# A change to a kernel

A Trainium2 kernel in Tile. Each change is traced through the code before it is run; then its result is given, and at the end why.

## The inputs

From the reference program:

~~~python
D_MODEL = 2048
BATCH = 1
SEQ = 512
DEPTH = 2
EPS = 1e-6
Q_BLOCK = 128
NEG_INF = -1e30
FORCE = 1e9
NSA_HEADS = 16
NSA_GROUPS = 2
NSA_HPG = NSA_HEADS // NSA_GROUPS
NSA_DK = 64
NSA_DV = 64
NSA_CMP_HID = 64
CMP_LEN = 32
CMP_STRIDE = 16
SLC_LEN = 64
SLC_TOPK = 16
WINDOW = 512
MLA_HEADS = 8
Q_LORA = 512
KV_LORA = 512
QK_NOPE = 128
QK_ROPE = 64
V_HEAD = 128
ROPE_THETA = 10000.0
RWKV_HEAD = 64
RWKV_HEADS = D_MODEL // RWKV_HEAD
DECAY_LORA = 96
A_LORA = 96
LNX_EPS = 64e-5
NSA_Q_W = NSA_HEADS * NSA_DK
NSA_KV_W = 6 * NSA_GROUPS * NSA_DK
NSA_G_W = 3 * NSA_HEADS
NSA_Z_W = NSA_HEADS * NSA_DV
MLA_QA_W = Q_LORA
MLA_KVA_W = KV_LORA + QK_ROPE
MLA_Z_W = MLA_HEADS * V_HEAD
IN0_SIZES = (NSA_Q_W, NSA_KV_W, NSA_G_W, NSA_Z_W, MLA_QA_W, MLA_KVA_W, MLA_Z_W)
IN0_W = NSA_Q_W + NSA_KV_W + NSA_G_W + NSA_Z_W + MLA_QA_W + MLA_KVA_W + MLA_Z_W
MIX0_W = NSA_HEADS * NSA_DV + MLA_HEADS * V_HEAD
kernel_name = "nsa_mla_rwkv7_adaln_hybrid"
~~~

The reference program's inputs, by name, type and shape:

~~~text
x: float32 [1, 512, 2048]
c: float32 [1, 2048]
norm_g: float32 [2, 2048]
ada_w: float32 [2, 2048, 6144]
ada_b: float32 [2, 6144]
final_g: float32 [2048]
a_w_in: float32 [1, 2048, 4976]
a_w_out: float32 [1, 2048, 2048]
nsa_pe_k: float32 [1, 32, 64]
nsa_w1_k: float32 [1, 32, 64, 64]
nsa_b1_k: float32 [1, 64]
nsa_w2_k: float32 [1, 64, 64]
nsa_pe_v: float32 [1, 32, 64]
nsa_w1_v: float32 [1, 32, 64, 64]
nsa_b1_v: float32 [1, 64]
nsa_w2_v: float32 [1, 64, 64]
mla_qa_g: float32 [1, 512]
mla_w_qb: float32 [1, 512, 1536]
mla_kva_g: float32 [1, 512]
mla_w_kvb: float32 [1, 512, 2048]
r_mu: float32 [1, 6, 2048]
r_w_r: float32 [1, 2048, 2048]
r_w_k: float32 [1, 2048, 2048]
r_w_v: float32 [1, 2048, 2048]
r_w_z: float32 [1, 2048, 2048]
r_w_o: float32 [1, 2048, 2048]
r_w0: float32 [1, 2048]
r_w1: float32 [1, 2048, 96]
r_w2: float32 [1, 96, 2048]
r_a0: float32 [1, 2048]
r_a1: float32 [1, 2048, 96]
r_a2: float32 [1, 96, 2048]
r_k_k: float32 [1, 2048]
r_k_a: float32 [1, 2048]
r_r_k: float32 [1, 2048]
r_lnx_g: float32 [1, 2048]
r_lnx_b: float32 [1, 2048]
~~~

## The kernel

This version passes the check below. Parts that the changes do not touch are left out, as marked.

~~~python
import math
from contextlib import ExitStack
import concourse.bass as bass
import concourse.tile as tile
from concourse import mybir
from concourse._compat import with_exitstack
F32 = mybir.dt.float32
R32 = mybir.dt.float32r
BF16 = mybir.dt.bfloat16
AF = mybir.ActivationFunctionType
ALU = mybir.AluOpType
AX = mybir.AxisListType
PSUM = bass.MemoryType.PSUM
DRAM = bass.MemoryType.DRAM
P = 128
D = 2048
S = 512
KT = D // P
EPS = 1e-6
NEG = -1e30
VEC = {}
_n = 0
# ... lines 23 to 27 left out
NVEC = _n
C_ID, C_ONE, C_BD, C_CEN = 0, 128, 256, 384
NCA = 512
A_DIST, A_CMP, A_ROW = 0, 512, 640
NC0 = 644
M_MM, M_CQ, M_SQ, M_CK, M_SK = 0, 512, 1024, 1536, 2048
NCM = 2560
B_GM, B_AM, B_SCAN = 0, 128, 192
NC1 = 704
@with_exitstack
def _trunk(ctx, tc, d, out, stop=None):
    nc = tc.nc
    def pool(**k):
        return tc.tile_pool(reuse_waits="tile", **k)
    cp = ctx.enter_context(pool(name="cp", bufs=1))
    dr = ctx.enter_context(tc.tile_pool(name="dr", bufs=1, space=DRAM))
    vec = cp.tile([P, NVEC], F32, name="vec")
    nc.sync.dma_start(vec, d["vec"])
    ca = cp.tile([P, C_BD], F32, name="ca")
    nc.sync.dma_start(ca, d["ca"][:, :C_BD])
    ident, ones = ca[:, C_ID:C_ID + P], ca[:, C_ONE:C_ONE + P]
    bdr = cp.tile([P, 2 * P], R32, name="bdr")
    with pool(name="cin", bufs=1) as cin:
        bdt = cin.tile([P, 2 * P], F32, name="bdt")
# ... lines 52 to 54 left out
    epst = cp.tile([P, 2], F32, name="epst")
    nc.vector.memset(epst[:, 0:1], EPS)
    nc.vector.memset(epst[:, 1:2], 64e-5)
    zero = cp.tile([P, 1], F32, name="zero")
    nc.vector.memset(zero, 0.0)
    mod = cp.tile([P, 2, 48], F32, name="mod")
    gs = cp.tile([P, 2, KT], F32, name="gs")
    def v_(name, i=0, n=1):
        o = VEC[name] + i
        return vec[:, o:o + n]
    def f32(ap):
        return ap.bitcast(F32)
    def split(hi, lo, src):
        nc.scalar.activation(hi, src, AF.Copy)
        nc.vector.tensor_tensor(lo, src, f32(hi), op=ALU.subtract)
    wraw = ctx.enter_context(pool(name="wraw", bufs=2))
    whl = ctx.enter_context(pool(name="whl", bufs=3))
    wcount = [0]
    def uid():
        wcount[0] += 1
        return wcount[0]
    def wload(src, kt, f, whole=0):
        u = uid()
        raw = wraw.tile([P, 1024], F32, tag="raw", name=f"raw{u}")
        hi = whl.tile([P, 1024], R32, tag="wh", name=f"wh{u}")
        lo = whl.tile([P, 1024], R32, tag="wl", name=f"wl{u}")
        n = kt * f
        nc.sync.dma_start(raw[:, :n], src)
        split(hi[:, whole:n], lo[:, whole:n], raw[:, whole:n])
        if whole:
            return hi, lo, raw
        v = lambda t: t[:, :n].rearrange("p (k f) -> p k f", f=f)
        return v(hi), v(lo)
    def bdmm(ps, mat, hi, lo):
        nc.tensor.matmul(ps, mat, hi, start=True, stop=False)
        nc.tensor.matmul(ps, mat, lo, start=False, stop=True)
    def mm3(ps, ah, al, bh, bl, start, stop_):
        nc.tensor.matmul(ps, ah, bh, start=start, stop=False)
        nc.tensor.matmul(ps, al, bh, start=False, stop=False)
        nc.tensor.matmul(ps, ah, bl, start=False, stop=stop_)
    def project(ps, src, xh, xl, kts=KT, f=P):
        step = max(1, 1024 // f)
        for k0 in range(0, kts, step):
            n = min(step, kts - k0)
            wh, wl = wload(src[:, k0 * f:(k0 + n) * f], n, f)
            for k in range(n):
                kk = k0 + k
                mm3(ps, wh[:, k, :], wl[:, k, :], xh[kk], xl[kk], kk == 0, kk == kts - 1)
    class Tiles:
        def __init__(self, src, xh, xl, ps, n=2, total=KT, first=True):
            self.a, self.ps, self.n, self.total, self.first, self.done = (src, xh, xl), ps, n, total, first, {}
        def __getitem__(self, p):
            src, xh, xl = self.a
            if p not in self.done:
                lead = p == 0 and self.first or p == self.total - self.n
                js = range(p, p + self.n) if lead else [p]
                pss = [self.ps(j) for j in js]
                for k0 in range(0, KT, 8):
# ... lines 113 to 117 left out
                self.done.update(zip(js, pss))
            return self.done.pop(p)
    class Ada:
        def __init__(self, bufs, n=1024, i0=0, i1=D, where=None):
            self.stack = ExitStack()
            self.n, self.i0, self.i1 = n, i0, i1
            self.pool = where or self.stack.enter_context(pool(name=f"ada{uid()}", bufs=bufs, side="right"))
            self.bufs = bufs
            self.sc = self.pool.tile([P, i1 - i0], F32, tag="adac", name=f"sc{uid()}", bufs=1)
            nc.sync.dma_start(self.sc, d["c"][i0:i1].partition_broadcast(P))
            for o in range(0, i1 - i0, n):
                hs = self.sc[:, o:o + n]
                th = self.tile()
                nc.scalar.activation(th, hs, AF.Tanh, scale=0.5)
                nc.vector.scalar_tensor_tensor(hs, th, 1.0, hs, op0=ALU.add, op1=ALU.mult)
        def tile(self):
            return self.pool.tile([P, self.n], F32, tag="adaw", name=f"adaw{uid()}", bufs=self.bufs)
        def col(self, layer, j):
            m = mod[:, layer, j:j + 1]
            for i in range(self.i0, self.i1, self.n):
                w = self.tile()
                nc.sync.dma_start(w, d["ada"][layer, j][:, i:i + self.n])
                nc.vector.tensor_tensor_reduce(w, w, self.sc[:, i - self.i0:i - self.i0 + self.n], 0.5,
                                               v_("ada_b", layer * 48 + j) if i == 0 else m,
                                               op0=ALU.mult, op1=ALU.add, accum_out=m)
        def scale_shift(self, layer, kt):
            self.col(layer, kt)
            self.col(layer, KT + kt)
            gain(layer, kt)
    def gain(layer, kt):
        nc.vector.scalar_tensor_tensor(gs[:, layer, kt:kt + 1], mod[:, layer, KT + kt:KT + kt + 1], 1.0,
                                       v_("norm_g", layer * KT + kt), op0=ALU.add, op1=ALU.mult)
    def rstd_of(pool, ps, n, eps, name):
        rs = pool.tile([P, S], F32, tag="rsr", bufs=1, name=f"rs_{name}")
        nc.scalar.activation(rs, ps, AF.Sqrt, bias=eps, scale=1.0 / n)
        nc.vector.reciprocal(rs, rs)
        return rs
    x1d = dr.tile([KT, P, S], F32, name="x1d")
    yd = dr.tile([KT, P, S], F32, name="yd")
    latd = dr.tile([8, P, S], F32, name="latd")
    szd = dr.tile([8, P, S], F32, name="szd")
    rsd = dr.tile([2, P, S], F32, name="rsd")
    kped = dr.tile([P, S], F32, name="kped")
    H = ExitStack()
    c0p = H.enter_context(pool(name="c0p", bufs=1, side="right"))
    c0 = c0p.tile([P, NC0], F32, name="c0")
    hp = H.enter_context(pool(name="hp", bufs=1, side="right"))
    hh = [hp.tile([P, S], R32, name=f"hh{k}") for k in range(KT)]
    hl = [hp.tile([P, S], R32, name=f"hl{k}") for k in range(KT)]
    ssl = [hp.tile([P, S], F32, name=f"ssl{i}") for i in range(2)]
    ada = Ada(6)
    with ExitStack() as st0:
        xp = st0.enter_context(pool(name="xp", bufs=1))
        tp = st0.enter_context(pool(name="tp", bufs=2))
        xt = [xp.tile([P, S], F32, name=f"xt{k}") for k in range(KT)]
        for k in range(KT):
            nc.sync.dma_start(xt[k], d["x"][k])
        with pool(name="pss0", bufs=1, space=PSUM) as pss:
            ss = pss.tile([P, S], F32, name="ss0")
            for k in range(KT):
                sq = tp.tile([P, S], F32, tag="t", name=f"sq{k}")
                nc.scalar.activation(sq, xt[k], AF.Square)
                nc.tensor.matmul(ss, ones, sq, start=k == 0, stop=k == KT - 1)
            rs = rstd_of(tp, ss, D, epst[:, 0:1], "x0")
        psk = st0.enter_context(pool(name="psk", bufs=1, space=PSUM))
        acc = [psk.tile([P, S], F32, name=f"acc{j}") for j in range(8)]
        for k in range(KT):
            ada.scale_shift(0, k)
            t = tp.tile([P, S], F32, tag="t", name=f"t{k}")
            nc.gpsimd.tensor_tensor(t, xt[k], rs, op=ALU.mult)
            h = tp.tile([P, S], F32, tag="h", name=f"h{k}")
            nc.scalar.activation(h, t, AF.Identity, bias=mod[:, 0, k:k + 1], scale=gs[:, 0, k:k + 1])
            split(hh[k], hl[k], h)
            wh, wl = wload(d["win_a"][k], 1, 1024)
# ... lines 192 to 195 left out
        for j in range(8):
            t = tp.tile([P, S], F32, tag="t", name=f"lt{j}")
            if j % 2:
                nc.vector.tensor_copy(t, acc[j])
            else:
                nc.scalar.activation(t, acc[j], AF.Copy)
            nc.sync.dma_start(latd[j], t)
            sq = tp.tile([P, S], F32, tag="h", name=f"sql{j}") if j % 4 else ssl[j // 4]
            nc.scalar.activation(sq, t, AF.Square)
            if j % 4:
                nc.vector.tensor_tensor(ssl[j // 4], ssl[j // 4], sq, op=ALU.add)
    ada.stack.close()
    with ExitStack() as L0:
        pp = L0.enter_context(pool(name="pp", bufs=2, space=PSUM))
# ... lines 210 to 213 left out
        PIECES = (([(0, 0, 2), (1, 1, 1)],), ([(0, 2, 2), (1, 2, 2)], [(2, 2, 2), (3, 3, 1)]))
        def scores_exp(ps, bias, n, scale, pt, sums):
            mn = at.tile([P, 1], F32, tag="mn", name=f"mn{uid()}", bufs=6)
            nc.vector.tensor_tensor_reduce(pt, ps, bias, -scale, 3e38, op0=ALU.add, op1=ALU.min, accum_out=mn)
            nc.scalar.activation(pt, pt, AF.Exp, bias=mn, scale=-1.0, accum_out=sums)
        def pv(o, piece, blocks, vh, vl, first, last, nm):
            ncol = sum(n for _, _, n in piece) * P
            pt = ppt.tile([P, S], F32, tag="pt", name=f"pt_{nm}")
# ... lines 222 to 226 left out
            th = at.tile([P, S], R32, tag="pth", bufs=3, name=f"pth_{nm}")
            tl = at.tile([P, S], R32, tag="ptl", bufs=3, name=f"ptl_{nm}")
# ... lines 229 to 239 left out
        with ExitStack() as ns:
            n1 = ns.enter_context(pool(name="n1", bufs=1))
            V = [n1.tile([P, 4, 2, 2, 64], R32, name=f"V{i}") for i in range(2)]
            gt = n1.tile([P, 4, 48], F32, name="gt")
            vc_h = n1.tile([P, 2, P], R32, name="vc_h")
            KC = 32 + 1024
            Kh = [n1.tile([P, KC], R32, name=f"Kh{g}") for g in range(2)]
            Kl = [n1.tile([P, KC], R32, name=f"Kl{g}") for g in range(2)]
            with pool(name="n3", bufs=1) as n3:
                for tb2 in range(2):
                    pst = [pp.tile([P, S], F32, tag="pj", name=f"pst{tb2}{u}") for u in range(2)]
# ... lines 251 to 266 left out
                for i in range(2):
                    ps = pp.tile([P, S], F32, tag="pj", name=f"ps_k{i}")
                    project(ps, d["win_b"][11 + i], hh, hl)
                    pk = ps.rearrange("p (j t) -> p j t", t=P)
                    for g in range(2):
# ... lines 272 to 275 left out
                        nc.scalar.activation(kv(Kh[g])[og], pk[gr], AF.Copy)
                        nc.vector.tensor_tensor(kv(Kl[g])[gr], pk[gr], f32(kv(Kh[g]))[gr], op=ALU.subtract)
                        nc.vector.tensor_tensor(kv(Kl[g])[og], pk[gr], f32(kv(Kh[g]))[gr], op=ALU.subtract)
                w2 = n3.tile([P, 2, 64], F32, name="w2")
                nc.sync.dma_start(w2, d["cw2"])
                pe = n3.tile([P, 2, 32], F32, name="pe")
                nc.sync.dma_start(pe, d["cpe"])
                for i in range(2):
                    ps = pp.tile([P, S], F32, tag="pj", name=f"ps_c{i}")
                    project(ps, d["win_b"][9 + i], hh, hl)
                    raw = n3.tile([P, S], F32, tag="craw", name=f"craw{i}")
                    nc.scalar.activation(raw, ps, AF.Copy)
                    w1 = n3.tile([P, 32, 64], F32, tag="cw1", name=f"cw1{i}")
                    nc.sync.dma_start(w1, d["cw1"][i])
                    im = n3.tile([P, 32, 31], F32, tag="cim", name=f"cim{i}")
                    rv = raw.rearrange("p (m b) -> p b m", b=16)
                    for a in range(2):
                        nc.vector.tensor_tensor(im[:, 16 * a:16 * a + 16], rv[:, :, a:a + 31],
                                                pe[:, i, 16 * a:16 * a + 16][:, :, None].to_broadcast([P, 16, 31]), op=ALU.add)
                    hid = n3.tile([P, 31], F32, tag="chid", name=f"chid{i}")
                    tnh = n3.tile([P, 31], F32, tag="ctnh", name=f"ctnh{i}")
                    ph = psc.tile([P, S], F32, tag="sc", name=f"ph{i}")
                    for l in range(32):
                        for g in range(2):
                            gr = slice(64 * g, 64 * g + 64)
                            nc.tensor.matmul(ph[gr, :31], w1[gr, l], im[gr, l], start=l == 0, stop=l == 31)
                    nc.scalar.activation(hid, ph[:, :31], AF.Identity, bias=v_("b1_k" if i == 0 else "b1_v"))
                    nc.scalar.activation(tnh, hid, AF.Tanh, scale=0.5)
                    nc.vector.scalar_tensor_tensor(hid, tnh, 1.0, hid, op0=ALU.add, op1=ALU.mult)
                    nc.vector.tensor_scalar(hid, hid, 0.5, None, op0=ALU.mult)
                    pc = psc.tile([P, S], F32, tag="sc", name=f"pc{i}")
                    if i == 0:
# ... lines 308 to 310 left out
                        for g in range(2):
# ... lines 312 to 316 left out
                            nc.scalar.activation(Kh[g][og, :31], pc[gr, :31], AF.Copy)
                            nc.vector.tensor_tensor(Kl[g][gr, :31], pc[gr, :31], f32(Kh[g])[gr, :31], op=ALU.subtract)
                            nc.vector.tensor_tensor(Kl[g][og, :31], pc[gr, :31], f32(Kh[g])[gr, :31], op=ALU.subtract)
                    else:
                        pc2 = psc.tile([P, S], F32, tag="sc", name="pc2")
                        pcg = (pc, pc2)
                        for g in range(2):
                            gr = slice(64 * g, 64 * g + 64)
                            nc.tensor.matmul(pcg[g][:31, :64], hid[gr], w2[gr, 1], start=True, stop=True)
                        nc.vector.tensor_copy(vc_h[:96], zero[:96, :, None].to_broadcast([96, 2, P]))
                        for g in range(2):
                            nc.scalar.activation(vc_h[0:31, g, :64], pcg[g][:31, :64], AF.Copy)
                            nc.scalar.activation(vc_h[64:95, g, :64], pcg[g][:31, :64], AF.Copy)
                            nc.vector.tensor_tensor(vc_h[32:63, g, :64], pcg[g][:31, :64], f32(vc_h)[0:31, g, :64], op=ALU.subtract)
            n2 = ns.enter_context(pool(name="n2", bufs=1))
            def nsa_proj(hpair):
                g = hpair // 4
                ps = pp.tile([P, S], F32, tag="pj", name=f"ps_q{hpair}")
                project(ps, d["win_b"][13 + hpair], hh, hl)
                qs_ = []
                for u in range(2):
                    gr = slice(64 * u, 64 * u + 64)
                    og = slice(64 - 64 * u, 128 - 64 * u)
                    q = n2.tile([P, S], R32, tag=f"qst{u}", name=f"qst{hpair}{u}", bufs=2)
                    nc.scalar.activation(q[gr], ps[gr], AF.Copy)
                    nc.vector.tensor_tensor(q[og], ps[gr], f32(q)[gr], op=ALU.subtract)
                    qs_.append(q)
                ps = pp.tile([P, S], F32, tag="pj", name=f"ps_nz{hpair}")
                project(ps, d["win_b"][21 + hpair], hh, hl)
                tz = n2.tile([P, S], F32, tag="tz", name=f"tz{hpair}")
                nc.scalar.activation(tz, ps, AF.Tanh, scale=0.5)
                szs = []
                for u in range(2):
                    gr = slice(64 * u, 64 * u + 64)
                    sz = n2.tile([64, S], F32, tag=f"nsz{u}", bufs=2, name=f"nsz{hpair}{u}")
                    nc.vector.scalar_tensor_tensor(sz, tz[gr], 1.0, ps[gr], op0=ALU.add, op1=ALU.mult)
                    szs.append(sz)
                return qs_, szs
            def nsa_attn(hpair, qs_, szs):
                g = hpair // 4
                y = at.tile([P, S], F32, tag="y", bufs=1, name=f"yn{hpair}")
                for u in range(2):
# ... lines 359 to 362 left out
                    bias = n2.tile([P, S + P], F32, tag="bias", name=f"bias{head}", bufs=2)
                    nc.gpsimd.tensor_scalar(bias, c0[:, A_DIST:A_DIST + S + P], slope, 1.0, op0=ALU.mult, op1=ALU.mult)
                    o = po.tile([P, S], F32, tag="o", name=f"o{nm}")
                    pc = psc.tile([P, S], F32, tag="sc", name=f"sc_c{nm}")
# ... lines 367 to 370 left out
                    cs = at.tile([P, 4, 32], F32, tag="cs", name=f"cs{nm}")
                    cm = at.tile([P, 4, 4], F32, tag="cm", name=f"cm{nm}")
                    nc.vector.tensor_tensor(cs.rearrange("p b n -> p (b n)"), pc[:, :P], bias[:, S:], op=ALU.add)
                    nc.vector.tensor_reduce(cm[:, 0], cs, axis=AX.X, op=ALU.max)
                    nc.vector.tensor_tensor(cs, cs, cm[:, 0][:, :, None].to_broadcast([P, 4, 32]), op=ALU.subtract)
                    nc.scalar.activation(cs, cs, AF.Exp, scale=0.125)
                    nc.vector.tensor_reduce(cm[:, 1], cs, axis=AX.X, op=ALU.add)
                    nc.vector.reciprocal(cm[:, 2], cm[:, 1])
                    nc.vector.tensor_tensor(cm[:, 3], cm[:, 2], gt[:, :, 3 * head], op=ALU.mult)
                    pcm = at.tile([P, 4, 3, 32], F32, tag="pcm", bufs=1, name=f"pcm{nm}")
                    for r in range(3):
                        nc.gpsimd.tensor_tensor(pcm[:, :, r], cs, cm[:, 3][:, :, None].to_broadcast([P, 4, 32]), op=ALU.mult)
                    ptc = ppt.tile([P, S], F32, tag="pt", name=f"ptc{nm}")
                    for qb in range(4):
                        nc.tensor.transpose(ptc[:96, qb * P:(qb + 1) * P], pcm[:, qb].rearrange("p r n -> p (r n)"), ident)
                    pch = at.tile([96, S], R32, tag="pch", bufs=1, name=f"pch{nm}")
                    nc.scalar.activation(pch, ptc[:96], AF.Copy)
                    nc.vector.tensor_tensor(pch[64:96], ptc[64:96], f32(pch)[64:96], op=ALU.subtract)
                    nc.tensor.matmul(o, vc_h[:96, g], pch, start=True, stop=False)
                    for qbp in range(2):
                        sums = at.tile([P, 4], F32, tag="sums4", name=f"sums{nm}{qbp}", bufs=4)
                        pb = {}
                        for i in range(2):
# ... lines 394 to 396 left out
                            for b in range(2):
                                ps = psc.tile([P, S], F32, tag="sc", name=f"sc{nm}{qb}{b}")
# ... lines 399 to 401 left out
                                pt = at.tile([P, S], F32, tag="p", name=f"p{nm}{qb}{b}", bufs=8)
                                scores_exp(ps[:, :n], bias[:, S - n:S], n, 0.125, pt[:, :n], sums[:, 2 * i + b:2 * i + b + 1])
                                pb[i, b] = pt
                        rec = at.tile([P, 2, 2], F32, tag="rec4", name=f"rec{nm}{qbp}", bufs=4)
                        nc.vector.reciprocal(rec.rearrange("p i b -> p (i b)"), sums)
                        nc.vector.tensor_tensor(rec, rec, gt[:, 2 * qbp:2 * qbp + 2, 3 * head + 1:3 * head + 3], op=ALU.mult)
                        for b in range(2):
# ... lines 409 to 412 left out
                            for ip, piece in enumerate(PIECES[qbp]):
                                pv(o, piece, lambda j, q_: pb[q_ % 2, b][:, j * P:(j + 1) * P],
                                   lambda j: V[b][:, j, g].rearrange("p a d -> p (a d)"), None,
                                   False, qbp == 1 and b == 1 and ip == 1, f"{nm}{qbp}{b}{ip}")
                    ol = at.tile([64, S], F32, tag="ol", name=f"ol{nm}", bufs=1)
                    nc.scalar.activation(ol, o[64:], AF.Copy)
                    nc.vector.tensor_tensor(ol, o[:64], ol, op=ALU.add)
                    nc.vector.tensor_tensor(y[64 * u:64 * u + 64], ol, szs[u], op=ALU.mult)
                nc.sync.dma_start(yd[hpair], y)
            def gate_mla(head):
                if head == 8:
                    ps = pp.tile([P, S], F32, tag="pj", name="ps_kpe")
                    project(ps, d["win_b"][0], hh, hl)
                    kpe = n2.tile([P, S], F32, tag="sz", bufs=2, name="kpe")
                    nc.scalar.activation(kpe, ps, AF.Copy)
                    nc.sync.dma_start(kped, kpe)
                    return
                ps = pp.tile([P, S], F32, tag="pj", name=f"ps_z{head}")
                project(ps, d["win_b"][1 + head], hh, hl)
                sz = n2.tile([P, S], F32, tag="sz", bufs=2, name=f"sz{head}")
                nc.scalar.activation(sz, ps, AF.Tanh, scale=0.5)
                nc.vector.scalar_tensor_tensor(sz, sz, 1.0, ps, op0=ALU.add, op1=ALU.mult)
                nc.sync.dma_start(szd[head], sz)
            SCHED = ((8, 0, 1), (2,), (3,), (4,), (5,), (6,), (7,), ())
            pend = nsa_proj(0)
            for i in range(2):
                ss = po.tile([P, S], F32, tag="o", name=f"ssl{i}")
                nc.tensor.matmul(ss, ones, ssl[i], start=True, stop=True)
                nc.sync.dma_start(rsd[i], rstd_of(n2, ss, 512, epst[:, 0:1], f"l{i}"))
            for hpair in range(8):
# ... lines 443 to 446 left out
                if hpair % 4 == 0:
                    ad1 = Ada(2, 512, 256 * hpair, 256 * hpair + 1024, where=n2)
                for j in range(8 * (hpair % 4), 8 * (hpair % 4) + 8):
                    ad1.col(1, j)
                for head in SCHED[hpair]:
                    gate_mla(head)
        H.close()
        ada = Ada(3)
        NH = ExitStack()
        nhp = NH.enter_context(pool(name="nhp", bufs=1, side="right"))
        nh = [nhp.tile([P, S], R32, name=f"nh{j}") for j in range(8)]
        nl = [nhp.tile([P, S], R32, name=f"nl{j}") for j in range(8)]
        for i in (1, 0):
            rs = nhp.tile([P, S], F32, tag="rsl", name=f"rsl{i}")
            nc.sync.dma_start(rs, rsd[i])
            for j in range(4 * i, 4 * i + 4):
                lt = nhp.tile([P, S], F32, tag="lat", name=f"lat{j}", bufs=3)
                nc.sync.dma_start(lt, latd[j])
                nc.vector.scalar_tensor_tensor(lt, lt, v_(("qa_g", "kva_g")[i], j % 4), rs, op0=ALU.mult, op1=ALU.mult)
                split(nh[j], nl[j], lt)
        with ExitStack() as ml:
            m1 = ml.enter_context(pool(name="m1", bufs=1))
            m2 = ml.enter_context(pool(name="m2", bufs=1))
            cm_ = m1.tile([P, NCM], F32, name="cm_")
            nc.sync.dma_start(cm_, d["cm"])
            ps = at.tile([P, S], F32, tag="p", bufs=8, name="kpe_in")
            nc.sync.dma_start(ps, kped)
            kr = at.tile([P, S], F32, tag="p", bufs=8, name="kr")
            kr2 = at.tile([P, S], F32, tag="p", bufs=8, name="kr2")
            nc.vector.tensor_tensor(kr[:64], ps[:64], cm_[:64, M_CK:M_CK + S], op=ALU.mult)
            nc.vector.tensor_tensor(kr2[:64], ps[64:], cm_[64:, M_SK:M_SK + S], op=ALU.mult)
            nc.vector.tensor_tensor(kr[:64], kr[:64], kr2[:64], op=ALU.add)
            krh = [m1.tile([P, S], R32, name=f"krh{i}") for i in range(2)]
            krl = [m1.tile([P, S], R32, name=f"krl{i}") for i in range(2)]
            for i in range(2):
                nc.vector.tensor_copy(krh[i], zero.to_broadcast([P, S]))
                nc.vector.tensor_copy(krl[i], zero.to_broadcast([P, S]))
                for s_ in range(2):
# ... lines 485 to 487 left out
                    full = at.tile([P, S], F32, tag="p", bufs=8, name=f"kfull{i}{s_}")
                    nc.scalar.activation(full[o:o + 32], src, AF.Copy)
                    nc.vector.tensor_tensor(krl[i][o:o + 32], full[o:o + 32], f32(krh[i])[o:o + 32], op=ALU.subtract)
            scale = 192 ** -0.5
            def pair(hpair):
                wh, wl = wload(d["wkvb_v"][hpair], 4, 256)
                vh = m2.tile([P, 4, 256], R32, tag="vh", bufs=2, name=f"vh{hpair}")
                vl = m2.tile([P, 4, 256], R32, tag="vl", bufs=2, name=f"vl{hpair}")
                for tb in range(0, 4, 2):
                    ps = pp.tile([P, S], F32, tag="pj", name=f"ps_v{hpair}{tb}")
# ... lines 498 to 504 left out
                ps = pp.tile([P, S], F32, tag="pj", name=f"ps_qr{hpair}")
                project(ps, d["wqb"][8 + hpair], nh, nl, kts=4)
                t1 = m2.tile([P, S], F32, tag="qr1", name=f"qr1{hpair}")
                t2 = m2.tile([P, S], F32, tag="qr2", name=f"qr2{hpair}")
                nc.vector.tensor_tensor(t1, ps, cm_[:, M_CQ:M_CQ + S], op=ALU.mult)
                nc.vector.tensor_tensor(t2[:64], ps[64:], cm_[64:, M_SQ:M_SQ + S], op=ALU.mult)
                nc.vector.tensor_tensor(t2[64:], ps[:64], cm_[:64, M_SQ:M_SQ + S], op=ALU.mult)
                nc.vector.tensor_tensor(t1, t1, t2, op=ALU.add)
                qrh = m2.tile([P, S], R32, tag="qrh", bufs=2, name=f"qrh{hpair}")
                qrl = m2.tile([P, S], R32, tag="qrl", bufs=2, name=f"qrl{hpair}")
                split(qrh, qrl, t1)
                return vh, vl, qrh, qrl
            def proj(head):
                nm = f"m{head}"
                qk = []
                for w_, xs, c_ in (("q", 0, "wqb"), ("k", 4, "wkvb_k")):
                    ps = pp.tile([P, S], F32, tag="pj", name=f"ps_{w_}{nm}")
                    project(ps, d[c_][head], nh[xs:xs + 4], nl[xs:xs + 4], kts=4)
                    a = m2.tile([P, S], R32, tag=f"{w_}h", name=f"{w_}h{nm}", bufs=3)
                    b = m2.tile([P, S], R32, tag=f"{w_}l", name=f"{w_}l{nm}", bufs=3)
                    split(a, b, ps)
                    qk.append((a, b))
                sz = m2.tile([P, S], F32, tag="sz", name=f"sz{nm}", bufs=2)
                nc.sync.dma_start(sz, szd[head])
                return qk, sz
            def attend(head, vh, vl, qrh, qrl, qk, sz):
                u, nm = head % 2, f"m{head}"
                (qh, ql), (kh, kl) = qk
                o = po.tile([P, S], F32, tag="o", name=f"o{nm}")
                first = True
                for qbp in range(2):
                    sums = at.tile([P, 2], F32, tag="sums", name=f"sums{nm}{qbp}", bufs=4)
                    pb = []
                    for i in range(2):
# ... lines 539 to 541 left out
                        ps = psc.tile([P, S], F32, tag="sc", name=f"sc{nm}{qb}")
                        mm3(ps[:, :n], qh[:, qs], ql[:, qs], kh[:, :n], kl[:, :n], True, False)
                        mm3(ps[:, :n], qrh[:, qs], qrl[:, qs], krh[u][:, :n], krl[u][:, :n], False, True)
                        pt = at.tile([P, S], F32, tag="p", name=f"p{nm}{qb}", bufs=8)
# ... lines 546 to 548 left out
                    rec = at.tile([P, 2], F32, tag="rec", name=f"rec{nm}{qbp}", bufs=4)
# ... lines 550 to 559 left out
                y = at.tile([P, S], F32, tag="y", bufs=1, name=f"y{nm}")
                nc.vector.tensor_tensor(y, o, sz, op=ALU.mult)
                nc.sync.dma_start(yd[8 + head], y)
                for k in range(2):
                    ada.col(0, 2 * KT + 2 * head + k)
            nxt = pair(0), [proj(0)]
            for hp in range(4):
# ... lines 567 to 571 left out
                while run:
                    run = [g for g in run if next(g, 0) is None]
        NH.close()
    X1 = ExitStack()
    x1p = X1.enter_context(pool(name="x1p", bufs=1, side="right"))
    x1 = [x1p.tile([P, S], F32, name=f"x1_{k}") for k in range(KT)]
    with ExitStack() as so:
        yp = so.enter_context(pool(name="yp", bufs=1))
        y2 = so.enter_context(pool(name="y2", bufs=3))
        pw = so.enter_context(pool(name="pw", bufs=4, space=PSUM))
        ssq = x1p.tile([P, S], F32, name="ssq")
        yh, yl = [], []
        for k in range(KT):
            t = y2.tile([P, S], F32, tag="yl_", name=f"yld{k}")
            nc.sync.dma_start(t, yd[k])
            a = yp.tile([P, S], R32, name=f"yh{k}")
            b = yp.tile([P, S], R32, name=f"yl{k}")
# ... lines 589 to 591 left out
        ot_ = Tiles(d["wout"], yh, yl, lambda j: pw.tile([P, S], F32, tag="pw", name=f"pw{j}"))
        for j in range(KT):
            xr = y2.tile([P, S], F32, tag="xr", name=f"xr{j}")
            nc.sync.dma_start(xr, d["x"][j])
            ps = ot_[j]
            nc.vector.scalar_tensor_tensor(x1[j], ps, mod[:, 0, 2 * KT + j:2 * KT + j + 1], xr, op0=ALU.mult, op1=ALU.add)
            nc.sync.dma_start(x1d[j], x1[j])
            sq = y2.tile([P, S], F32, tag="sq", name=f"sq1_{j}")
            nc.scalar.activation(sq if j else ssq, x1[j], AF.Square)
            if j:
                (nc.gpsimd if j < KT - 1 else nc.vector).tensor_tensor(ssq, ssq, sq, op=ALU.add)
            gain(1, j)
    if stop == "x1":
        for k in range(KT):
            nc.sync.dma_start(out[k], x1[k])
        X1.close()
        ada.stack.close()
        return
    CE = math.exp(-0.5)
    NP, NC_, C = KT, 8, 64
    scr = lambda n, *shape: dr.tile(list(shape), F32, name=n)
# ... lines 613 to 618 left out
    unu, unt = scr("unu", 4, P, 1024), scr("unt", 4, 64, 1024)
    c1p = ctx.enter_context(pool(name="c1p", bufs=1))
    c1 = c1p.tile([P, NC1], F32, name="c1")
    nc.sync.dma_start(c1, d["c1"])
    gm, am, smask = c1[:, B_GM:B_GM + P], c1[:, B_AM:B_AM + C], c1[:, B_SCAN:B_SCAN + S]
    omu = c1p.tile([P, 96], F32, name="omu")
    nc.vector.tensor_scalar(omu, v_("mu", 0, 96), -1.0, 1.0, op0=ALU.mult, op1=ALU.add)
    nw0 = c1p.tile([P, 32], F32, name="nw0")
    nc.vector.tensor_scalar(nw0, v_("w0", 0, 32), -1.0, None, op0=ALU.mult)
    oka = c1p.tile([P, 16], F32, name="oka")
    nc.vector.tensor_scalar(oka, v_("k_a", 0, 16), -1.0, 1.0, op0=ALU.mult, op1=ALU.add)
    dm = c1p.tile([P, NP, NC_], F32, name="dm")
    xv = ctx.enter_context(pool(name="xv", bufs=16))
    bp = ctx.enter_context(pool(name="bp2", bufs=2))
    def mix(i, k, h, eng, hi=None, lo=None):
        t = bp.tile([P, S], F32, tag="mx", name=f"mx{i}_{k}")
        m = i * KT + k
        if eng == "pool":
            nc.gpsimd.tensor_scalar(t, h[:, 1:], omu[:, m:m + 1], 1.0, op0=ALU.mult, op1=ALU.mult)
        else:
            nc.scalar.activation(t, h[:, 1:], AF.Identity, scale=omu[:, m:m + 1])
        nc.vector.scalar_tensor_tensor(t, h[:, :S], v_("mu", m), t, op0=ALU.mult, op1=ALU.add)
        if hi is not None:
            split(hi, lo, t)
        return t
    def sigmoid(t):
        nc.scalar.activation(t, t, AF.Ln, bias=1.0)
        nc.scalar.activation(t, t, AF.Exp, scale=-1.0)
    def xtile(n):
        return (xv.tile([P, S], R32, tag="xh", name=f"xh{n}"), xv.tile([P, S], R32, tag="xl", name=f"xl{n}"))
    def htile(n):
        h = bp.tile([P, S + 1], F32, tag="hin", name=f"hin{n}")
        nc.vector.memset(h[:, 0:1], 0.0)
        return h
    def version(i):
        his, los = [], []
        for k in range(KT):
            hi, lo = xtile(f"{i}_{k}")
            h = htile(f"{i}_{k}")
            nc.sync.dma_start(h[:, 1:], hd[k])
            mix(i, k, h, "act", hi, lo)
            his.append(hi)
            los.append(lo)
        return his, los
    with ExitStack() as kp:
        lp = kp.enter_context(pool(name="lp", bufs=1))
# ... lines 665 to 668 left out
        pss = pa.tile([P, S], F32, tag="pa", name="pss1")
        nc.tensor.matmul(pss, ones, ssq, start=True, stop=True)
        rs = rstd_of(bp, pss, D, epst[:, 0:1], "x1")
        plo = [pl.tile([P, S], F32, tag="pl", name=f"ps_lora{i}") for i in range(2)]
        acck = [pj.tile([P, S], F32, tag="pj", name=f"ps_k1_{j}") for j in range(2)]
        acck += [pi.tile([P, S], F32, tag="pi", name=f"ps_k1_{j}") for j in (2, 3)]
        xk = ([], [])
        with pool(name="sp", bufs=2) as sp:
            for k in range(KT):
                h = sp.tile([P, S + 1], F32, tag="h", name=f"hn{k}", bufs=3)
                nc.gpsimd.memset(h[:, 0:1], 0.0)
                t = sp.tile([P, S], F32, tag="t", name=f"t1_{k}")
                nc.gpsimd.tensor_tensor(t, x1[k], rs, op=ALU.mult)
                nc.scalar.activation(h[:, 1:], t, AF.Identity, bias=mod[:, 1, k:k + 1], scale=gs[:, 1, k:k + 1])
                nc.sync.dma_start(hd[k], h[:, 1:])
                nc.gpsimd.tensor_tensor(t, h[:, :S], h[:, 1:], op=ALU.subtract)
                mix1 = lambda i: (sp.tile([P, S], F32, tag="m", name=f"m{i}_{k}", bufs=3), v_("mu", i * KT + k))
                wh, wl, raw = wload(d["win_k"][k], 1, 704, whole=192)
                hi, lo = xtile(f"2_{k}")
                x, mu = mix1(2)
                nc.vector.scalar_tensor_tensor(x, t, mu, h[:, 1:], op0=ALU.mult, op1=ALU.add)
                split(hi, lo, x)
                xk[0].append(hi)
# ... lines 692 to 695 left out
                for i, o in ((1, 0), (4, 96)):
                    x, mu = mix1(i)
                    nc.vector.scalar_tensor_tensor(x, t, mu, h[:, 1:], op0=ALU.mult, op1=ALU.add)
                    nc.tensor.matmul(plo[o // 96][:96], raw[:, o:o + 96], x, start=k == 0, stop=k == KT - 1)
        X1.close()
        ada.stack.close()
        lora = []
        for i in range(2):
            t = lp.tile([96, S], F32, tag="lt", name=f"lt{i}")
            nc.scalar.activation(t, plo[i][:96], AF.Copy if i else AF.Tanh)
            hi = lp.tile([96, S], R32, name=f"lh{i}")
            lo = lp.tile([96, S], R32, name=f"ll{i}")
# ... lines 708 to 711 left out
        u4 = lp.tile([P, 4, NC_, C], F32, name="u4")
        nc.gpsimd.memset(u4, 0.0)
        def blocks(g, h, b, b2):
            o = 64 * h + 32 * b
            return atd[g, o:o + 32, :, :, 32 * b2:32 * b2 + 32].rearrange("s r c t -> s (r c) t")
        def inverse(g):
            U = kw.tile([P, 32, 32], F32, tag="U", name=f"U{g}", bufs=1)
# ... lines 719 to 723 left out
            tmp = kw.tile([P, 16 * 16], F32, tag="Ut", name=f"Ut{g}", bufs=1)
            for s_ in range(1, 31):
                n = 31 - s_
                tv = tmp[:, :s_ * n].rearrange("p (a b) -> p a b", b=n)
                nc.gpsimd.tensor_tensor(tv, U[:, :s_, s_:s_ + 1].to_broadcast([P, s_, n]),
                                        U[:, s_:s_ + 1, s_ + 1:].to_broadcast([P, s_, n]), op=ALU.mult)
                nc.gpsimd.tensor_tensor(U[:, :s_, s_ + 1:], U[:, :s_, s_ + 1:], tv, op=ALU.add)
            return U
        def store(g, U):
            T = kw.tile([64, 32, 32], F32, tag="v1", name=f"T{g}", bufs=1)
            nc.gpsimd.tensor_copy(T, U[:64].rearrange("p s t -> p t s"))
            nc.gpsimd.dma_start(unu[g], U.rearrange("p s t -> p (s t)"))
            nc.gpsimd.dma_start(unt[g], T.rearrange("p s t -> p (s t)"))
        def inverse2(g):
            t11, t12, v1 = (kw.tile([P, 32, 32], F32, tag=n, name=f"inv2{n}_{g}", bufs=1) for n in ("t11", "t12", "v1"))
# ... lines 739 to 747 left out
            for h in range(2):
                lo, hi = slice(64 * h, 64 * h + 32), slice(64 * h + 32, 64 * h + 64)
                for q in range(2):
                    qs = slice(16 * q, 16 * q + 16)
                    pv1 = pi.tile([P, 16, 32], F32, tag="pi", name=f"pv1_{g}{h}{q}")
# ... lines 753 to 755 left out
                for q in range(2):
                    qs = slice(16 * q, 16 * q + 16)
                    pu = pi.tile([P, 16, 32], F32, tag="pi", name=f"pu_{g}{h}{q}")
# ... lines 759 to 762 left out
        kt = Tiles(d["rwk"], *xk, lambda p: pj.tile([P, S], F32, tag="pj", name=f"ps_k1_{p + 4}"), total=NP - 4, first=False)
        l2 = []
        T_ = lambda n, p, shape=(P, S), **k: kw.tile(list(shape), F32, tag=n, name=f"{n}{p}", **k)
        c3 = lambda ap: ap.rearrange("p (c t) -> p c t", t=C)
        def keys(p):
            vp = lambda n: v_(n, p)
            if p % 2 == 0:
                l2.clear()
                for n_ in ("rw2", "ra2"):
                    raw = lp.tile([96, 256], F32, tag="l2raw", name=f"l2raw{n_}{p}")
                    nc.sync.dma_start(raw, d[n_][:, p * P:(p + 2) * P])
                    hi = lp.tile([96, 256], R32, tag=f"l2h{n_}", name=f"l2h{n_}{p}")
                    lo = lp.tile([96, 256], R32, tag=f"l2l{n_}", name=f"l2l{n_}{p}")
                    split(hi, lo, raw)
                    l2.append((hi, lo))
            ps = acck[p] if p < 4 else kt[p - 4]
            cs = slice((p % 2) * P, (p % 2 + 1) * P)
            pu_ = []
            for i in range(2):
                u = pl.tile([P, S], F32, tag="pl", name=f"pl{p}{i}")
# ... lines 783 to 787 left out
            L = th
            nc.vector.tensor_tensor_scan(L, smask, th, 0.0, op0=ALU.mult, op1=ALU.add)
            ep = T_("ep", p, (P, NC_, C + 1))
            nc.vector.memset(ep[:, :, 0:1], 1.0)
# ... lines 792 to 801 left out
            nc.scalar.activation(kk, ps, AF.Identity, scale=vp("k_k"))
            sq = T_("sq", p)
            nc.scalar.activation(sq, kk, AF.Square)
            sqh, sql = (kw.tile([P, S], R32, tag=f"sq{i}", name=f"sq{i}_{p}", bufs=1) for i in range(2))
            split(sqh, sql, sq)
            km = T_("km", p)
            nc.scalar.activation(km, ta, AF.Identity, bias=oka[:, p:p + 1], scale=vp("k_a"))
            nc.vector.tensor_tensor(km, ps, km, op=ALU.mult)
            return ep, em, ta, kk, sq, sqh, sql, km
        def chunks(p, ep, em, ta, kk, sq, sqh, sql, km):
            pn = pa.tile([P, S], F32, tag="pa", name=f"pn{p}")
            bdmm(pn, bdr, sqh, sql)
            nc.vector.tensor_scalar(sq, pn, 1e-24, None, op0=ALU.max)
            nc.scalar.activation(sq, sq, AF.Ln)
            nc.scalar.activation(sq, sq, AF.Exp, scale=-0.5)
            nc.vector.tensor_tensor(kk, kk, sq, op=ALU.mult)
            bk = T_("bk", p, (P, NC_, 2, C), bufs=1)
            bh = bk[:, :, 0]
# ... lines 820 to 826 left out
            pn = pa.tile([P, S], F32, tag="pa", name=f"pat{p}")
# ... lines 828 to 832 left out
            at_ = T_("at", p, (P, NC_, C), bufs=1)
            nc.vector.tensor_tensor(at_, pn.rearrange("p (c t) -> p c t", t=C), am[:, None, :].to_broadcast([P, NC_, C]), op=ALU.mult)
            nc.sync.dma_start(atd[p // 4, :, p % 4], at_)
        nxt = keys(0)
        for p in range(NP):
# ... lines 838 to 841 left out
            if p % 4 == 3:
                if p > 4:
                    store(p // 4 - 1, U)
                U = inverse(p // 4)
# ... lines 846 to 848 left out
        vt_ = Tiles(d["rwv"], *xv_, lambda p: pj.tile([P, S], F32, tag="pj", name=f"ps_v1_{p}"))
        for p in range(NP):
            ps = vt_[p]
            vf = kw.tile([P, S], F32, tag="th", name=f"vf{p}")
            nc.scalar.activation(vf, ps, AF.Copy)
            nc.sync.dma_start(vfd[p], vf)
            pt = pl.tile([P, S], F32, tag="pl", name=f"pvt{p}")
            for b in range(4):
                nc.tensor.transpose(pt[:, b * P:(b + 1) * P], vf[:, b * P:(b + 1) * P], ident)
            vt = kw.tile([P, S], F32, tag="ta", name=f"vt{p}")
# ... lines 859 to 868 left out
    with ExitStack() as rp:
# ... lines 870 to 874 left out
        py = rp.enter_context(pool(name="pyr", bufs=2, space=PSUM))
        A_, B_ = slice(0, 64), slice(64, 128)
        HEADS = ((0, A_, B_), (1, B_, A_))
        c3 = lambda ap: ap.rearrange("p (c t) -> p c t", t=C)
        rt_ = Tiles(d["rwr"], *version(0), lambda p: pj.tile([P, S], F32, tag="pj", name=f"ps_r1_{p}"))
        def prepare(p, sa):
            ps = rt_[p]
            ep = r2.tile([P, S], F32, tag="epr", name=f"epr_{p}")
# ... lines 883 to 885 left out
            W = lambda n, *shape, **k: rw.tile([P, *shape], F32, tag=n, name=f"{n}_{p}", **k)
# ... lines 887 to 899 left out
            rk = r2.tile([P, S], F32, tag="rk", name=f"rk_{p}")
# ... lines 901 to 903 left out
            rkh, rkl = (r2.tile([P, S], R32, tag=f"rkp{i}", name=f"rk{i}_{p}") for i in range(2))
            split(rkh, rkl, rk)
            pb = pg.tile([P, S], F32, tag="g", name=f"pb{p}")
            bdmm(pb, bdr, rkh, rkl)
            nc.vector.tensor_tensor(vf, pb, vf, op=ALU.mult)
            for hf in range(2):
                for u, own, oth in HEADS:
                    g = pg.tile([P, 4, P], F32, tag="g", name=f"g{p}{hf}{u}")
# ... lines 912 to 917 left out
            for u, own, oth in HEADS:
                g = pg.tile([P, S], F32, tag="g", name=f"gt{p}{u}")
# ... lines 920 to 923 left out
        def states(q):
            return [rw.tile([P, 2, NC_, C], F32, tag=f"sa{u}", name=f"sa{u}_{q}", bufs=2) for u in range(2)]
        def recur(q, sa, ops):
            PU = [(i, u, own) for i in range(2) for u, own, _ in HEADS]
            for u, own, oth in HEADS:
                nc.vector.memset(sa[u][own, :, 0], 0.0)
            y = [py.tile([P, S], F32, tag="y", name=f"y{q}{i}") for i in range(2)]
            for c in range(NC_):
                cc = slice(c * C, c * C + C)
                px = pc.tile([P, 2, C], F32, tag="c", name=f"px{q}{c}")
                for i, u, own in PU:
                    nc.tensor.matmul(px[own, i], ops[i][0][u][:, c, :C], sa[u][:, i, c], start=True, stop=True)
                xn = r2.tile([P, 2, C], F32, tag="xn", name=f"xn{q}{c}", bufs=2)
# ... lines 937 to 939 left out
                if c < NC_ - 1:
                    t = r2.tile([P, 2, C], F32, tag="sd", name=f"sd{q}{c}", bufs=2)
                    for u, own, oth in HEADS:
                        nc.vector.tensor_tensor(t[own], sa[u][own, :, c], dm[own, 2 * q:2 * q + 2, c:c + 1].to_broadcast([64, 2, C]), op=ALU.mult)
                pa_ = pc.tile([P, 2, C], F32, tag="c", name=f"psa{q}{c}")
# ... lines 945 to 948 left out
                if c < NC_ - 1:
                    pd = pc.tile([P, 2, C], F32, tag="c", name=f"psd{q}{c}")
# ... lines 951 to 959 left out
        def norm(p, y, vf):
            part = lambda i, n: r2.tile([P, S], R32, tag=f"ysp{i}", name=f"ysp{i}{n}_{p}")
            yh_, yl_ = part(0, "y"), part(1, "y")
            split(yh_, yl_, y)
            pm = pg.tile([P, S], F32, tag="g", name=f"pm{p}")
            bdmm(pm, cenr, yh_, yl_)
            yc = r2.tile([P, S], F32, tag="yc", name=f"yc{p}")
            nc.vector.tensor_copy(yc, pm)
            ys = r2.tile([P, S], F32, tag="ys", name=f"ys{p}")
# ... lines 969 to 971 left out
            pm = pg.tile([P, S], F32, tag="g", name=f"pq{p}")
# ... lines 973 to 991 left out
        zt_ = Tiles(d["rwz"], *version(5), lambda p: pj.tile([P, S], F32, tag="pj", name=f"ps_z1_{p}"))
        for p in range(NP):
            ps = zt_[p]
            t = r2.tile([P, S], F32, tag="epr", name=f"zt{p}")
# ... lines 996 to 999 left out
    with ExitStack() as fo:
# ... lines 1001 to 1005 left out
        for k in range(KT):
            a = f2.tile([P, S], F32, tag="ya", bufs=3, name=f"ya{k}")
            b = f2.tile([P, S], F32, tag="yb", bufs=3, name=f"yb{k}")
# ... lines 1009 to 1011 left out
            hi = xv.tile([P, S], R32, tag="xh", name=f"oyh{k}")
            lo = xv.tile([P, S], R32, tag="xl", name=f"oyl{k}")
# ... lines 1014 to 1016 left out
        ada = Ada(4)
        ssq = x2p.tile([P, S], F32, name="ssqf")
        x2 = []
        ot_ = Tiles(d["rwo"], yh, yl, lambda j: pw.tile([P, S], F32, tag="pw", name=f"pwo{j}"))
        for j in range(KT):
            xr = f2.tile([P, S], F32, tag="xr", name=f"xrf{j}")
# ... lines 1023 to 1025 left out
            x = x2p.tile([P, S], F32, name=f"x2_{j}")
            nc.vector.scalar_tensor_tensor(x, ps, mod[:, 1, 2 * KT + j:2 * KT + j + 1], xr, op0=ALU.mult, op1=ALU.add)
            sq = f2.tile([P, S], F32, tag="sqf", name=f"sqf{j}") if j else ssq
# ... lines 1029 to 1032 left out
        ss = psf.tile([P, S], F32, name="ssf")
        nc.tensor.matmul(ss, ones, ssq, start=True, stop=True)
        rs = rstd_of(f2, ss, D, epst[:, 0:1], "f")
# ... lines 1036 to 1039 left out
def _layout(inp):
    import numpy as np
    f = lambda n: np.asarray(inp[n])
    A = {}
# ... lines 1044 to 1052 left out
    def tiles(w, cols):
        K = w.shape[0]
        t = w[:, np.asarray(cols).reshape(-1)].reshape(K // P, P, len(cols), -1)
        return t.transpose(2, 1, 0, 3).reshape(len(cols), P, -1)
# ... lines 1057 to 1124 left out
def _program(arrays, **kw):
    import concourse.bacc as bacc
    nc = bacc.Bacc("TRN2", target_bir_lowering=False, num_devices=1)
    d = {k: nc.dram_tensor(f"in_{k}", v.shape, F32, kind="ExternalInput").ap() for k, v in arrays.items()}
    out = nc.dram_tensor("out_t", (KT, P, S), F32, kind="ExternalOutput").ap()
    with tile.TileContext(nc) as tc:
        _trunk(tc, d, out, **kw)
    return nc
def kernel(**inputs):
    import numpy as np
    from concourse.bass_utils import run_bass_kernel_spmd
    arrays = _layout(inputs)
    nc = _program(arrays)
    r = run_bass_kernel_spmd(nc, [{f"in_{k}": v for k, v in arrays.items()}], core_ids=[0])
    o = r.results[0]["out_t"]
    return np.ascontiguousarray(o.reshape(D, S).T)[None]
~~~

## The check

Each version is built for the chip and then run in the instruction-level simulator with its race detector on. The run must end, and the outputs must be finite and agree with the reference within bounds. A version can fail by a data race, a semaphore race, a deadlock, NaN or inf, wrong values, a read of memory that it has not written, or a refusal by the build. The simulator fills memory that was never written with NaN and refuses most reads of bytes that still belong to an earlier tile. Tile gives a tile its slot at its first write; tiles of one tag take their slots in the order in which the code first writes them, while other ready work may be reordered; a deadlock over slots is found when the kernel is built.

## Change 1, to the kernel above

~~~diff
--- before.py
+++ after.py
@@ -35,7 +35,7 @@
 B_GM, B_AM, B_SCAN = 0, 128, 192
 NC1 = 704
 @with_exitstack
-def _trunk(ctx, tc, d, out, stop=None):
+def _trunk(ctx, tc, d, out):
     nc = tc.nc
     def pool(**k):
         return tc.tile_pool(reuse_waits="tile", **k)
@@ -451,7 +451,9 @@
                 for head in SCHED[hpair]:
                     gate_mla(head)
         H.close()
-        ada = Ada(3)
+        SQ = ExitStack()
+        ssq = SQ.enter_context(pool(name="sqp", bufs=1, side="right")).tile([P, S], F32, name="ssq")
+        ada = Ada(2)
         NH = ExitStack()
         nhp = NH.enter_context(pool(name="nhp", bufs=1, side="right"))
         nh = [nhp.tile([P, S], R32, name=f"nh{j}") for j in range(8)]
@@ -572,14 +574,10 @@
                 while run:
                     run = [g for g in run if next(g, 0) is None]
         NH.close()
-    X1 = ExitStack()
-    x1p = X1.enter_context(pool(name="x1p", bufs=1, side="right"))
-    x1 = [x1p.tile([P, S], F32, name=f"x1_{k}") for k in range(KT)]
     with ExitStack() as so:
-        yp = so.enter_context(pool(name="yp", bufs=1))
-        y2 = so.enter_context(pool(name="y2", bufs=3))
+        y2 = so.enter_context(pool(name="y2", bufs=3, side="right"))
+        yp = so.enter_context(pool(name="yp", bufs=1, side="right"))
         pw = so.enter_context(pool(name="pw", bufs=4, space=PSUM))
-        ssq = x1p.tile([P, S], F32, name="ssq")
         yh, yl = [], []
         for k in range(KT):
             t = y2.tile([P, S], F32, tag="yl_", name=f"yld{k}")
@@ -594,19 +592,15 @@
             xr = y2.tile([P, S], F32, tag="xr", name=f"xr{j}")
             nc.sync.dma_start(xr, d["x"][j])
             ps = ot_[j]
-            nc.vector.scalar_tensor_tensor(x1[j], ps, mod[:, 0, 2 * KT + j:2 * KT + j + 1], xr, op0=ALU.mult, op1=ALU.add)
-            nc.sync.dma_start(x1d[j], x1[j])
-            sq = y2.tile([P, S], F32, tag="sq", name=f"sq1_{j}")
-            nc.scalar.activation(sq if j else ssq, x1[j], AF.Square)
+            x1 = y2.tile([P, S], F32, tag="x1", name=f"x1_{j}")
+            nc.vector.scalar_tensor_tensor(x1, ps, mod[:, 0, 2 * KT + j:2 * KT + j + 1], xr, op0=ALU.mult, op1=ALU.add)
+            nc.sync.dma_start(x1d[j], x1)
+            sq = y2.tile([P, S], F32, tag="sq", name=f"sq1_{j}") if j else ssq
+            nc.scalar.activation(sq, x1, AF.Square)
             if j:
                 (nc.gpsimd if j < KT - 1 else nc.vector).tensor_tensor(ssq, ssq, sq, op=ALU.add)
             gain(1, j)
-    if stop == "x1":
-        for k in range(KT):
-            nc.sync.dma_start(out[k], x1[k])
-        X1.close()
-        ada.stack.close()
-        return
+    ada.stack.close()
     CE = math.exp(-0.5)
     NP, NC_, C = KT, 8, 64
     scr = lambda n, *shape: dr.tile(list(shape), F32, name=n)
@@ -677,11 +671,12 @@
             for k in range(KT):
                 h = sp.tile([P, S + 1], F32, tag="h", name=f"hn{k}", bufs=3)
                 nc.gpsimd.memset(h[:, 0:1], 0.0)
-                t = sp.tile([P, S], F32, tag="t", name=f"t1_{k}")
-                nc.gpsimd.tensor_tensor(t, x1[k], rs, op=ALU.mult)
+                t = sp.tile([P, S], F32, tag="t", bufs=4, name=f"t1_{k}")
+                nc.sync.dma_start(t, x1d[k])
+                nc.gpsimd.tensor_tensor(t, t, rs, op=ALU.mult)
                 nc.scalar.activation(h[:, 1:], t, AF.Identity, bias=mod[:, 1, k:k + 1], scale=gs[:, 1, k:k + 1])
                 nc.sync.dma_start(hd[k], h[:, 1:])
-                nc.gpsimd.tensor_tensor(t, h[:, :S], h[:, 1:], op=ALU.subtract)
+                nc.vector.tensor_tensor(t, h[:, :S], h[:, 1:], op=ALU.subtract)
                 mix1 = lambda i: (sp.tile([P, S], F32, tag="m", name=f"m{i}_{k}", bufs=3), v_("mu", i * KT + k))
                 wh, wl, raw = wload(d["win_k"][k], 1, 704, whole=192)
                 hi, lo = xtile(f"2_{k}")
@@ -697,8 +692,7 @@
                     x, mu = mix1(i)
                     nc.vector.scalar_tensor_tensor(x, t, mu, h[:, 1:], op0=ALU.mult, op1=ALU.add)
                     nc.tensor.matmul(plo[o // 96][:96], raw[:, o:o + 96], x, start=k == 0, stop=k == KT - 1)
-        X1.close()
-        ada.stack.close()
+        SQ.close()
         lora = []
         for i in range(2):
             t = lp.tile([96, S], F32, tag="lt", name=f"lt{i}")
~~~

### Trace

1. The diff, hunk by hunk.
 - `_trunk` loses the parameter `stop`.
 - After `H.close()`: a new right-side pool `sqp` holds `ssq` [128, 512] F32, and `Ada(3)` becomes `Ada(2)`.
 - The output-projection block loses `X1`, `x1p` and the sixteen resident `x1_k` tiles. `y2` and `yp` move to the right side and swap order, and `ssq` no longer comes from `x1p`.
 - Loop `j`: `x1` is a `y2` tile of tag `x1` with 3 slots, and `sq` is allocated only for `j > 0`. The early return goes; `ada.stack.close()` moves up.
 - Loop `k`: tag `t` has 4 slots and is filled by DMA from `x1d[k]`. The gpsimd multiply works in place, and the subtract moves to `nc.vector`.
 - `X1.close()` and `ada.stack.close()` become `SQ.close()`.

2. Names. Does anything printed still use `stop`, `X1`, `x1p` or a list `x1`? `kernel` calls `_program(arrays)`, so `**kw` is empty and `_trunk(tc, d, out)` matches the new signature. `x1[j]`, `x1[k]` and both closes are replaced in the diff. Matmul `stop=` keywords are unrelated. Some later lines are left out and are not guessed at. No printed use is left dangling.

3. Pool nesting on the right side. Before the new lines the right side held `c0p`, `hp` and the first `ada`, which was closed earlier; `H.close()` removes the other two. Then the order is `sqp`, `ada`, `nhp`; `NH.close()` takes off `nhp`; `y2` and `yp` go on top. Leaving `so` closes `pw`, `yp`, `y2` in reverse order of entry. `ada.stack.close()` then takes off `ada`, and `SQ.close()` takes off `sqp`. Every close removes the topmost right-side pool. Left-side pools `c1p`, `xv`, `bp`, `lp`, `sp` are on the other stack, and `sp` is already closed by its `with` at `SQ.close()`.

4. Space. During MLA, `sqp` adds 2 KiB per partition and the dropped `adaw` slot returns 4 KiB, a net fall of 2 KiB. In the projection block 16 `x1_k` tiles (32 KiB) go; the new tag `x1` costs 3 x 2 KiB = 6 KiB. In the `k` loop tag `t` grows by 2 slots, 4 KiB, while 32 KiB of `x1` and the whole of `ada` are gone. Every phase shrinks.

5. `Ada(2)`. `__init__` with n=1024 and 2048 columns makes two `th` tiles: o=0 takes slot 0, o=1024 takes slot 1. Each is written by ScalarE Tanh and last read by the vector `scalar_tensor_tensor`. The first `col` makes `w` for i=0, which waits for the slot of `th` 0, whose reader precedes it; i=1024 takes the other. Could two live tiles ever be needed beyond two? Each `w` is loaded, multiplied in place by `tensor_tensor_reduce`, and dropped within its trip; nothing holds one while asking for another. A middle trip and the last trip repeat this with alternate slots, so no circle of waits forms.

6. Closing `ada` early. Who uses it after `so`? The layer-0 gate columns come from `ada.col(0, 2 * KT + 2 * head + k)`: heads 0 to 7, k 0 to 1, hence columns 32 to 47, all before `NH.close()`. Layer-1 columns 0 to 31 come from `ad1`: hpairs 0 to 3 cover `i` 0 to 1023 and hpairs 4 to 7 cover 1024 to 2047. `gain(1, j)` reads `mod` and writes `gs`, both in `cp`. The layer-1 gate has its own `Ada(4)` at the end. The old `ada` has no printed user in the `k` loop.

7. `ssq`. At j=0 `sq` is `ssq`, and Square writes all 128 x 512. j=1 to 14 add on gpsimd in place; j=15 adds on vector. Then `nc.tensor.matmul(pss, ones, ssq, ...)` reads it before `SQ.close()`. Each gpsimd add reads and writes the same partitions, and Tile orders the ScalarE, gpsimd, vector and TensorE accesses by tile history. Its bytes formerly belonged to `c0`, whose pool `c0p` was closed first; the pool's `reuse_waits="tile"` covers the handover. The first access is a full write.

8. Tag `x1` with 3 slots. Trip 0: vector writes `x1` from PSUM `ps` and SBUF `xr`, one PSUM tensor input, which the Trainium skill's PSUM page permits. DMA stores it to `x1d[0]`, and ScalarE squares it. Trip 3 reuses slot 0: the vector write must wait for the store and the Square of trip 0, neither of which needs trip 3. Trip 15 takes slot 0 likewise. `sq` takes its first slot at j=1, and j=0 never reserves one. No wait points forward.

9. The reload. Could `nc.sync.dma_start(t, x1d[k])` overtake the store of the same slice? The Trainium skill's DMA page says one queue does not order two DMAs, and that the completion semaphore is required. `x1d` is `dr.tile(...)` from a Tile DRAM pool, so store and load are both accesses of a tracked tile, and Tile emits that wait. All sixteen slices `x1d[0..15]` are stored in loop `j`, under that name, before loop `k` loads any. For k=15 the store was issued in trip 15. The ordering exists without relying on the queue.

10. Lifetime of `t`. In trip k: DMA writes it, gpsimd multiplies by `rs` in place, ScalarE reads it into `h[:, 1:]`, and vector overwrites it with `h[:, :S] - h[:, 1:]`. Then three vector `scalar_tensor_tensor` reads follow (mix 2, 1, 4). The overwrite must follow the ScalarE read; it also needs `h` from that very activation, so data order enforces it. `h` column 0 comes from the gpsimd memset, columns 1 to 512 from ScalarE, so all 513 are written. k=4 returns to slot 0 and its DMA waits for the vector reads of k=0, which depend on nothing later. `h` keeps 3 slots and `m` keeps 3.

11. Operands of the moved subtract. Both inputs and the output are F32 SBUF tiles starting at partition 0, so the Vector page's mixed-quadrant hang does not apply. The two input ranges overlap, but the output is another tile. The mixes that follow it on vector read `t` under a Tile wait. The in-place gpsimd multiply has SBUF operands only.

12. Forecast. Nothing traced leads to a failure. The riskiest new access is `nc.sync.dma_start(t, x1d[k])`, a DRAM read after a write on the same queue, closed by `x1d = dr.tile([KT, P, S], F32, name="x1d")`, which puts the dependence under Tile's tracking. The arithmetic is unchanged, since x1 makes a full F32 round trip. The remaining doubt lies in left-out lines that might use a removed name; the expectation is a pass.

Verdict before the run: it passes the check (chance of passing: 88 in 100).

### Result

The version passed the check.

## Why change 1 passed

A near version was refused by the build:

~~~text
ValueError: Not enough space for pool "m2" with 56 kb per partition, max_allocated=0 in MemoryType.SB. There was 54.53125 kb per partition left
  Pool allocated at kernel.py:471
  line 1131, in kernel: nc = _program(arrays)
  line 1125, in _program: _trunk(tc, d, out, **kw)
~~~

From that version to this one:

~~~diff
--- before.py
+++ after.py
@@ -454,5 +454,5 @@
         SQ = ExitStack()
         ssq = SQ.enter_context(pool(name="sqp", bufs=1, side="right")).tile([P, S], F32, name="ssq")
-        ada = Ada(3)
+        ada = Ada(2)
         NH = ExitStack()
         nhp = NH.enter_context(pool(name="nhp", bufs=1, side="right"))
@@ -677,5 +677,5 @@
                 nc.scalar.activation(h[:, 1:], t, AF.Identity, bias=mod[:, 1, k:k + 1], scale=gs[:, 1, k:k + 1])
                 nc.sync.dma_start(hd[k], h[:, 1:])
-                nc.gpsimd.tensor_tensor(t, h[:, :S], h[:, 1:], op=ALU.subtract)
+                nc.vector.tensor_tensor(t, h[:, :S], h[:, 1:], op=ALU.subtract)
                 mix1 = lambda i: (sp.tile([P, S], F32, tag="m", name=f"m{i}_{k}", bufs=3), v_("mu", i * KT + k))
                 wh, wl, raw = wload(d["win_k"][k], 1, 704, whole=192)
~~~

The place that the message names is SBUF during MLA. The change adds `ssq` as a [P, S] F32 tile in `sqp`: 512 x 4 bytes, 2 KiB per partition, open while `m2` is allocated. Pool `m2` needs 56 KiB: `vh`/`vl` 16, `qr1`/`qr2` 4, `qrh`/`qrl` 8, the q and k halves 24, `sz` 4.

The near version kept `ada = Ada(3)`, and its message gives 54.53125 KiB left, 1.46875 short. `Ada(2)` drops one `adaw` slot, [P, 1024] F32, 4 KiB, so by this count 58.53125 KiB remain, 2.53125 spare. The kernel before the change held three slots but no `sqp` there: 56.53125, fitting by 0.53125. The deciding rule, that a pool must fit in what is left, comes from the message; the sizes come from the code.

Two slots also suffice for order: `th` and `w` are each finished with before a third tile is needed.

The other difference, moving the subtract from `nc.gpsimd` to `nc.vector`, does not bear on the message. The near version was never run.

The new reload `nc.sync.dma_start(t, x1d[k])` is safe because `x1d` is a `dr.tile`, so Tile makes it wait for the store; the skill's DMA page says a shared queue would not.

On a chip. No chip run of this version is shown, and a pass in the simulator leaves that open.

The trace in hindsight. The forecast was right. Step 4 decided it: one `adaw` slot of 4 KiB returned against 2 KiB for `sqp`, a net fall in MLA. It did not form the `m2` total or show that the earlier margin was only 0.53125 KiB, so it did not say that `Ada(3)` with `sqp` would be refused. Step 5 correctly showed that two slots cause no circular wait, and step 9 correctly rested the reload on Tile's tracking instead of the queue. The doubt in step 12, that left-out lines might use a removed name, is settled by the pass: the version built and ran. Step 6 gives the layer-1 gate to `Ada(4)`, but the `col` calls for it are in left-out lines, so that sentence was an inference.

To carry over. When a tile's lifetime is moved earlier so that it spans another phase, add its bytes to that phase's pools and name the line that gives those bytes back, then check that any pool cut to fewer slots never needs more at once.
